# A change to a kernel

A Trainium2 kernel in raw Bass. Each change is traced through the code before it is run; then its result is given, and at the end why.

## The inputs

From the reference program:

~~~python
D_MODEL = 1024
BATCH = 1
SEQ = 512
DEPTH = 2
CHUNK = 64
Q_BLOCK = 128
HEAD_DIM = 64
A_HEADS = D_MODEL // HEAD_DIM
A_KV_HEADS = 4
IDX_HEADS = 8
IDX_DIM = 64
TOPK_MAX = 256
B_HEADS = D_MODEL // HEAD_DIM
D_FF = 4 * D_MODEL
ROPE_THETA = 10000.0
EPS = 1e-6
N_A = DEPTH // 2
N_B = DEPTH - N_A
A_Q = A_HEADS * HEAD_DIM
A_KV = A_KV_HEADS * HEAD_DIM
A_QI = IDX_HEADS * IDX_DIM
A_IN = A_Q + 2 * A_KV + A_QI + IDX_DIM + IDX_HEADS
A_SPLITS = [A_Q, A_Q + A_KV, A_Q + 2 * A_KV, A_Q + 2 * A_KV + A_QI, A_Q + 2 * A_KV + A_QI + IDX_DIM]
B_QK = B_HEADS * HEAD_DIM
B_KV_IN = 2 * B_QK + B_HEADS
N_MIXERS = 2
N_ATTN_LAYERS = (DEPTH + N_MIXERS - 1) // N_MIXERS
N_GMLP_LAYERS = DEPTH // N_MIXERS
N_HEADS = D_MODEL // HEAD_DIM
N_KV_HEADS = N_HEADS // 4
KV_GROUP = N_HEADS // N_KV_HEADS
Q_WIDTH = N_HEADS * HEAD_DIM
KV_WIDTH = N_KV_HEADS * HEAD_DIM
QKV_WIDTH = Q_WIDTH + 2 * KV_WIDTH
ROPE_PAIRS_AXIS = HEAD_DIM // 4
GRID_W = 64
GMLP_FFN = 6 * D_MODEL
N_MOD = 6
def setup_inputs(seed=0):
    out = dict(first_inputs(seed))
    for name, value in second_inputs(seed + 1).items():
        if name != "x":
            out[name + "_2"] = value
    return out
def setup_inputs(seed=0):
    import zlib
    import numpy as np
    out = dict(_drawn_inputs(seed))
    spreads = {}
    factors = {'g_attn_a': 3.299,
     'g_kv': 8.0,
     'g_attn_b': 8.0,
     'g_mlp': 4.682,
     'g_final': 5.289,
     'norm1_g_2': 2.997,
     'attn_q_norm_g_2': 8.0,
     'attn_k_norm_g_2': 8.0,
     'gmlp_b_in_2': 63.414,
     'gmlp_ln_g_2': 40.637,
     'gmlp_ln_b_2': 200.0,
     'gmlp_b_s_2': 43.427,
     'norm2_g_2': 8.0}
    for name, (base, spread) in spreads.items():
        noise = np.random.default_rng([zlib.crc32(name.encode()), seed]).standard_normal(out[name].shape)
        drawn = base * np.exp(spread * noise) if base else spread * noise
        out[name] = __import__('jax').numpy.asarray(drawn.astype(out[name].dtype))
    for name, factor in factors.items():
        out[name] = (out[name] * factor).astype(out[name].dtype)
    return out
~~~

## The kernel

This version passes the check below. Parts that the changes do not touch are left out, as marked.

~~~python
from contextlib import ExitStack
import numpy as np
import concourse.bass as bass
from concourse import mybir
ALU = mybir.AluOpType
ACT_F = mybir.ActivationFunctionType
F32 = mybir.dt.float32
F32R = mybir.dt.float32r
P = 128
S = 512
D = 1024
NT = S // P
KC = D // P
UC = 256
EPS = 1e-6
BIG = 1e30
USED = -3e38
SHUT = -1e38
STAGE = 99
class Engine:
    def __init__(self, sem):
        self.sem, self.count, self.seen, self.eng = sem, 0, {}, None
    def wait(self, waits):
        for sem, value in flat(waits):
            if self.seen.get(sem.name, 0) < value:
                self.seen[sem.name] = value
                self.eng.wait_ge(sem, value)
    def __call__(self, issue, *waits, inc=True):
        self.wait(waits)
        done = issue(self.eng)
        if not inc:
            return None
        done.then_inc(self.sem, 1)
        self.count += 1
        return (self.sem, self.count)
    def last(self):
        return (self.sem, self.count)
class Loader(Engine):
    def __init__(self):
        self.at, self.seen, self.eng = {}, {}, None
    def load(self, sem, issue, *waits):
        self.wait(waits)
        issue(self.eng).then_inc(sem, 16)
        self.at[sem.name] = self.at.get(sem.name, 0) + 16
        return (sem, self.at[sem.name])
def flat(waits):
    for w in waits:
        if w is None:
            continue
        if isinstance(w, tuple) and len(w) == 2 and isinstance(w[1], int):
            yield w
        else:
            yield from flat(w)
class Buf:
    def __init__(self, ap, free=()):
        self.ap, self.ready, self.free = ap, [], list(free)
class Split:
    def __init__(self, hi, lo, free=()):
        self.hi, self.lo = hi, lo
        self.ready = [[] for _ in range(KC)]
        self.free = list(free)
def program(nc, t, consts, out):
    with ExitStack() as ctx:
        PE, ACT, DVE, POOL = (Engine(ctx.enter_context(nc.semaphore(n))) for n in ("pe", "act", "dve", "pool"))
        SP, ACTQ = Loader(), Loader()
        for engine, issuer in ((PE, nc.tensor), (ACT, nc.scalar), (DVE, nc.vector), (POOL, nc.gpsimd), (SP, nc.sync), (ACTQ, nc.scalar)):
            engine.eng = issuer
        body(nc, ctx, t, consts, out, PE, ACT, DVE, POOL, SP, ACTQ)
def body(nc, ctx, t, consts, out, PE, ACT, DVE, POOL, SP, ACTQ):
    def sem(name):
        return ctx.enter_context(nc.semaphore(name))
    def sb(name, shape, dt=F32, stack=ctx):
        return stack.enter_context(nc.sbuf_tensor(name, shape, dt))
    banks = [Buf(ctx.enter_context(nc.psum_tensor(f"bank{i}", [P, 512], F32))) for i in range(8)]
    HT = sb("HT", [P, KC, S])
    h_ready = [[] for _ in range(KC)]
    X = Split(sb("Xhi", [P, KC, S], F32R), sb("Xlo", [P, KC, S], F32R))
    NRAW, NSP = 2, 2
    raw = [Buf(sb(f"raw{i}", [P, KC, UC])) for i in range(NRAW)]
    raw_sem = [sem(f"raw_in{i}") for i in range(NRAW)]
    whi = [sb(f"whi{i}", [P, KC, UC], F32R) for i in range(NSP)]
    wlo = [sb(f"wlo{i}", [P, KC, UC], F32R) for i in range(NSP)]
    wfree = [[] for _ in range(NSP)]
    tmp = [Buf(sb(f"tmp{i}", [P, S])) for i in range(4)]
    held = [Buf(sb(f"held{i}", [P, S])) for i in range(3)]
    rstd = Buf(sb("rstd", [P, S]))
    rope = [None]
    ident = sb("ident", [P, P])
    ones = sb("ones", [P, P])
    mean = sb("mean", [P, P])
    head_mean = sb("head_mean", [P, P])
    perm = [sb(f"perm{i}", [P, P]) for i in range(2)]
    one_hot = sb("one_hot", [P, 16])
    eps = sb("eps", [P, 1])
    V1 = sb("V1", [P, 114])
    V2 = sb("V2", [P, 96])
    bf = sb("bf", [P, 16])
    cond = sb("cond", [P, 3, KC])
    MOD = [sb(f"MOD{i}", [P, 48]) for i in range(2)]
    GM = sb("GM", [P, 4, KC])
    acc = [Buf(sb(f"acc{i}", [P, UC])) for i in range(2)]
    stats = sb("stats", [P, 6, 4])
    stat = [Buf(stats[:, i, :]) for i in range(6)]
    bst = sb("bst", [P, NT, 6, 6])
    mv = sb("mv", [P, NT, 2])
    rsv = sb("rsv", [P, NT])
    nmr = sb("nmr", [P, NT])
    tmp_at = [0]
    def scratch():
        b = tmp[tmp_at[0] % len(tmp)]
        tmp_at[0] += 1
        return b
    held_at = [0]
    def hold():
        b = held[held_at[0] % len(held)]
        held_at[0] += 1
        return b
    later = []
    def defer(n, fn):
        later.append([n, fn])
    def tick(force=False):
        for item in later:
            item[0] -= 1
        while True:
            due = [item for item in later if force or item[0] <= 0]
            if not due:
                return
            later.remove(due[0])
            due[0][1]()
    s_const = sem("const_in")
    def const(dst, name):
        src = consts[name]
        return SP.load(s_const, lambda e, dst=dst, src=src: e.dma_start(dst, src))
    s_ident = sem("ident_in")
    i_in = SP.load(s_ident, lambda e: e.dma_start(ident[:], consts["ident"]))
    DVE(lambda e: e.memset(mean[:], 1.0 / D))
    DVE(lambda e: e.memset(ones[:], 1.0))
    d_const = DVE(lambda e: e.memset(eps[:], EPS))
    s_vec = sem("vec_in")
    def phase_end():
        return [PE.last(), ACT.last(), DVE.last(), POOL.last()]
    def block_of(w, r0, c0, n):
        return w[r0:r0 + D, c0:c0 + n].rearrange("(c p) n -> p c n", p=P)
    plan = []
    def plan_cols(name, w, c0, n, r0=0):
        for c in range(c0, c0 + n, UC):
            k = min(UC, c0 + n - c)
            plan.append((name, block_of(w, r0, c, k), k))
# ... lines 149 to 151 left out
        def up_g(g):
            plan_cols(name + "u", up, g * D, D)
        def down_g(g):
            plan_cols(name + "d", down, 0, D, r0=g * D)
# ... lines 156 to 196 left out
    def load_next():
        n = loaded[0]
        if n >= len(plan):
            return
        name, src, k = plan[n]
        k = UC if name == "ada" else k
        place = raw[n % NRAW]
        loads[n] = SP.load(raw_sem[n % NRAW], lambda e, place=place, src=src, k=k: e.dma_start(place.ap[:, :, 0:k], src), place.free)
        place.free = []
        loaded[0] += 1
    gemm_no = [0]
    def split_next():
        while split_at[0] < len(plan):
            n = split_at[0]
            split_at[0] += 1
            if n >= loaded[0]:
                load_next()
            name, _, k = plan[n]
            place = raw[n % NRAW]
            if name == "ada":
                ada_unit(place, loads[n], *k)
                load_next()
                continue
            slot = gemm_no[0] % NSP
            gemm_no[0] += 1
            hi, lo = whi[slot], wlo[slot]
            ready = []
            for c0, c1 in ((0, KC // 2), (KC // 2, KC)):
                a = ACT(lambda e: e.activation(hi[:, c0:c1, 0:k], place.ap[:, c0:c1, 0:k], ACT_F.Copy), loads[n], wfree[slot])
                p = POOL(lambda e: e.tensor_tensor(
                    lo[:, c0:c1, 0:k], place.ap[:, c0:c1, 0:k], hi[:, c0:c1, 0:k].bitcast(F32), ALU.subtract), a, wfree[slot])
                ready += [[a, p]] * (KC // 2)
            place.free = [p]
            splits[n] = (name, slot, ready)
            load_next()
            return
    def ada_unit(place, arrived, layer, col):
# ... lines 234 to 238 left out
        place.free = [tok]
        a.ready = [tok]
        def sums():
            b = banks[7]
            for j in range(2):
                m = PE(lambda e, j=j: e.matmul(b.ap[:, j:j + 1], a.ap[:, j * P:(j + 1) * P], ones[:, 0:1], start=True, stop=True),
                       a.ready, b.free)
            a.free = [m]
            d = DVE(lambda e: e.tensor_tensor(MOD[layer][:, col:col + 2], b.ap[:, 0:2],
                                              V2[:, layer * 48 + col:layer * 48 + col + 2], ALU.add), m, v2_ready)
            b.free = [d]
            mod_ready[layer] = [d]
        defer(3, sums)
    current = []
    def unit(name):
        while used[0] not in splits:
            if plan[used[0]][0] == "ada" and used[0] < split_at[0]:
                used[0] += 1
                continue
            split_next()
        n = used[0]
        used[0] += 1
        got, slot, ready = splits.pop(n)
        assert got == name, (got, name)
        return slot, ready
    gb = [0]
    def gemm_bank():
        b = banks[gb[0] % 4]
        gb[0] += 1
        return b
    def gemm_fm(name, x, n_cols, evac):
        at = 0
        while at < n_cols:
            slot, ready = unit(name)
            split_next()
            k = min(UC, n_cols - at)
            for j in range(0, k, P):
                m_cols = min(P, k - j)
                b = gemm_bank()
                n = 0
                for c in range(KC):
                    for w, v in ((whi, x.hi), (whi, x.lo), (wlo, x.hi)):
                        m = PE(lambda e, w=w, v=v, c=c, j=j, n=n, b=b, m_cols=m_cols: e.matmul(
                            b.ap[0:m_cols, :], w[slot][:, c, j:j + m_cols], v[:, c, :], start=(n == 0), stop=(n == 3 * KC - 1)),
                            ready[c], b.free, x.ready[c], inc=(n == 3 * KC - 1))
                        n += 1
                x.free = [m]
                wfree[slot] = [m]
                tick()
                evac((at + j) // P, b, m)
            at += k
    def gemm_tm(name, x, n_cols, evac):
        at = 0
        while at < n_cols:
            slot, ready = unit(name)
            split_next()
            k = min(UC, n_cols - at)
            for i in range(NT):
                b = gemm_bank()
                n = 0
                for c in range(KC):
                    for v, w in ((x.hi, whi), (x.hi, wlo), (x.lo, whi)):
                        m = PE(lambda e, w=w, v=v, c=c, i=i, n=n, b=b, k=k: e.matmul(
                            b.ap[:, 0:k], v[:, c, i * P:(i + 1) * P], w[slot][:, c, 0:k], start=(n == 0), stop=(n == 3 * KC - 1)),
                            ready[c], b.free, x.ready[c], inc=(n == 3 * KC - 1))
                        n += 1
                x.free = [m]
                wfree[slot] = [m]
                tick()
                evac(i, at, k, b, m)
            at += k
    def to_split(full, ready, x, c):
        a = ACT(lambda e: e.activation(x.hi[:, c, :], full, ACT_F.Copy), ready, x.free)
        d = (POOL if c % 3 == 1 else DVE)(lambda e: e.tensor_tensor(x.lo[:, c, :], full, x.hi[:, c, :].bitcast(F32), ALU.subtract), a)
        x.ready[c] = [a, d]
        return d
    def square(c):
        b, q = banks[6], hold()
        a = ACT(lambda e: e.activation(q.ap[:], HT[:, c, :], ACT_F.Square), h_ready[c], q.free)
        def add():
            q.free = [PE(lambda e: e.matmul(b.ap[:], mean[:], q.ap[:], start=(c == 0), stop=(c == KC - 1)), a, b.free, d_const)]
        defer(1, add)
    def mean_square():
        tick(force=True)
        b, m = banks[6], PE.last()
        a = ACT(lambda e: e.activation(rstd.ap[:], b.ap[:], ACT_F.Sqrt, bias=eps[:, 0:1]), m, rstd.free)
        b.free = [a]
        d = DVE(lambda e: e.reciprocal(rstd.ap[:], rstd.ap[:]), a)
        rstd.ready = [d]
    def normed(x, gain, shift, ready):
        for c in range(KC):
            q = scratch()
            d = DVE(lambda e, q=q, c=c: e.scalar_tensor_tensor(q.ap[:], HT[:, c, :], gain[:, c:c + 1], rstd.ap[:], ALU.mult, ALU.mult),
                    rstd.ready, ready, q.free)
            if shift is not None:
                d = DVE(lambda e, q=q, c=c: e.tensor_scalar(q.ap[:], q.ap[:], shift[:, c:c + 1], None, ALU.add), d)
            rstd.free = [d]
            q.free = [to_split(q.ap[:], d, x, c)]
    def add_to_h(o, b, m, gate=None, ready=(), last=True):
        if gate is None:
            d = DVE(lambda e: e.tensor_tensor(HT[:, o, :], b.ap[:], HT[:, o, :], ALU.add), m, h_ready[o])
        else:
            d = DVE(lambda e: e.scalar_tensor_tensor(HT[:, o, :], b.ap[:], gate[:, o:o + 1], HT[:, o, :], ALU.mult, ALU.add), m, h_ready[o], ready)
        b.free = [d]
        h_ready[o] = [d]
        if last:
            square(o)
    def mlp(name, gate=None, ready=()):
        with ExitStack() as region:
            free = phase_end()
            H = [Split(sb(f"{name}Hhi{i}", [P, KC, S], F32R, region), sb(f"{name}Hlo{i}", [P, KC, S], F32R, region), free) for i in range(2)]
            def up(g):
                h = H[g % 2]
                write_after = list(h.free)
                def evac(o, b, m):
                    q, r = scratch(), scratch()
                    a = ACT(lambda e: e.activation(q.ap[:], b.ap[:], ACT_F.Relu), m, q.free)
                    b.free = [a]
                    a2 = ACT(lambda e: e.activation(h.hi[:, o, :], q.ap[:], ACT_F.Square), a, write_after)
                    d = DVE(lambda e: e.tensor_tensor(r.ap[:], q.ap[:], q.ap[:], ALU.mult), a, r.free)
                    q.free = [a2, d]
                    d = DVE(lambda e: e.tensor_tensor(h.lo[:, o, :], r.ap[:], h.hi[:, o, :].bitcast(F32), ALU.subtract), a2, d, write_after)
                    r.free = [d]
                    h.ready[o] = [a2, d]
                gemm_fm(name + "u", X, D, evac)
            def down(g):
                gemm_fm(name + "d", H[g % 2], D, lambda o, b, m: add_to_h(o, b, m, gate, ready, g == 3 and name != "m3"))
            for f, g in ((up, 0), (up, 1), (down, 0), (up, 2), (down, 1), (up, 3), (down, 2), (down, 3)):
                f(g)
    rb = [0]
    def rotate(src, ready, p, rows, done):
        b, CS = banks[4], rope[0]
        rb[0] += 1
        m = PE(lambda e: e.matmul(b.ap[0:rows, :], perm[p][0:rows, 0:rows], src.ap[0:rows, :], start=True, stop=True), ready, b.free, c_ready)
        r = scratch()
        d = DVE(lambda e: e.tensor_tensor(r.ap[0:rows, :], b.ap[0:rows, :], CS.ap[0:rows, 1, :], ALU.mult), m, r.free, CS.ready)
        b.free = [d]
        q = POOL(lambda e: e.tensor_tensor(src.ap[0:rows, :], src.ap[0:rows, :], CS.ap[0:rows, 0, :], ALU.mult), m, ready, CS.ready)
        d = done(src, r, [d, q])
        src.free, r.free = [d], [d]
    def add_into(dst, ready_list, on=None):
        def done(x1, x2, ready):
            d = (on or DVE)(lambda e: e.tensor_tensor(dst, x1.ap[:], x2.ap[:], ALU.add), ready)
            ready_list.append(d)
            return d
        return done
    def add_twice(dsts, ready_list):
        def done(x1, x2, ready):
            for i, dst in enumerate(dsts):
                for half in range(2):
                    d = DVE(lambda e, i=i, half=half, dst=dst: e.tensor_tensor(
                        dst[64 * half:64 * half + 64, :], x1.ap[64 * i:64 * i + 64, :], x2.ap[64 * i:64 * i + 64, :], ALU.add), ready)
            ready_list.append(d)
            return d
        return done
    def copy_out(b, m, rows=P):
        q = hold()
        a = ACT(lambda e: e.activation(q.ap[0:rows, :], b.ap[0:rows, :], ACT_F.Copy), m, q.free)
        b.free = [a]
        return q, a
    def attention(heads_q, heads_k, heads_v, mask, width, extra, ready, x, PB, PT):
        scale = 0.125
        steps = [(h, i) for h in range(16) for i in range(NT)]
        prob = {}
        write_after = list(x.free)
        def scores(n):
            h, i = steps[n]
            w = width(i)
            b, pb, st = banks[n % 3], PB[n % len(PB)], stat[n % len(stat)]
            q, k = heads_q(h, i), heads_k(h, w)
            e2 = extra(h, i, w) if extra else None
            m = PE(lambda e: e.matmul(b.ap[:, 0:w], q, k, start=True, stop=e2 is None), ready, b.free)
            if e2:
                l2, r2, tok = e2
                m = PE(lambda e: e.matmul(b.ap[:, 0:w], l2, r2, start=False, stop=True), tok)
                extra_free(h, m)
            mk = mask(i, w) if mask else None
            if mk is not None:
                d = DVE(lambda e: e.tensor_tensor_reduce(pb.ap[:, 0:w], b.ap[:, 0:w], mk, -scale, 3e38, ALU.add, ALU.min, st.ap[:, 0:1]),
                        m, pb.free, st.free)
            else:
                d = DVE(lambda e: e.tensor_scalar(pb.ap[:, 0:w], b.ap[:, 0:w], -scale, None, ALU.mult, ALU.min, accum_out=st.ap[:, 0:1]),
                        m, pb.free, st.free)
            b.free = [d]
            a = ACT(lambda e: e.activation(pb.ap[:, 0:w], pb.ap[:, 0:w], ACT_F.Exp, bias=st.ap[:, 0:1], scale=-1.0, accum_out=st.ap[:, 1:2]), d)
            d = DVE(lambda e: e.reciprocal(st.ap[:, 2:3], st.ap[:, 1:2]), a)
            g = DVE(lambda e: e.tensor_scalar(pb.ap[:, 0:w], pb.ap[:, 0:w], st.ap[:, 2:3], None, ALU.mult), d)
            st.free = [g]
            prob[n] = g
        def turn(n):
            h, i = steps[n]
            w = width(i)
            b, pb, pt = banks[(3, 4, 7)[n % 3]], PB[n % len(PB)], PT[h % 2]
            for j in range(0, w, P):
                m = PE(lambda e, j=j: e.transpose(b.ap[:, j:j + P], pb.ap[:, j:j + P], ident[:]), prob[n], b.free)
            pb.free = [m]
            dst = pt.ap[:, 0:w // P, i * P:(i + 1) * P]
            src = b.ap[:, 0:w].rearrange("p (j q) -> p j q", q=P)
            if n % 2:
                v = ACT(lambda e: e.activation(dst, src, ACT_F.Copy), m, pt.free)
            else:
                v = DVE(lambda e: e.tensor_copy(dst, src), m, pt.free)
            b.free = [v]
            if i == 0:
                pt.ready = []
            pt.ready.append(v)
        def values(h):
            b, pt = banks[5 + (h // 2) % 2], PT[h % 2]
            o = 64 * (h % 2)
            full = width(0) == S
            for j in range(NT):
                q0 = 0 if full else j * P
                v = heads_v(h, j)
                m = PE(lambda e, j=j, q0=q0, v=v: e.matmul(b.ap[o:o + 64, q0:S], v, pt.ap[:, j, q0:S], start=(j == 0), stop=(j == NT - 1)),
                       pt.ready, b.free)
            pt.free = [m]
            if h % 2:
                c = h // 2
                a = ACT(lambda e: e.activation(x.hi[:, c, :], b.ap[:], ACT_F.Copy), m, write_after)
                d = DVE(lambda e: e.tensor_tensor(x.lo[:, c, :], b.ap[:], x.hi[:, c, :].bitcast(F32), ALU.subtract), a)
                b.free = [d]
                x.ready[c] = [a, d]
        LAG = 4
        for n in range(len(steps) + LAG + 3):
            if LAG <= n < len(steps) + LAG:
                turn(n - LAG)
            if n < len(steps):
                scores(n)
            if n >= LAG + 5 - 1 and (n - LAG - 4) % NT == 0:
                values((n - LAG - 4) // NT)
        values(15)
    extra_hook = [None]
    def extra_free(h, m):
        extra_hook[0](h, m)
    with ExitStack() as region:
        XT = sb("XT", [P, NT, D], F32, region)
        R1 = sb("R1", [114, P], F32, region)
        R2 = sb("R2", [96, P], F32, region)
# ... lines 477 to 479 left out
        VEC = {}
        for name, src, n in (
            ("g_attn_a", t["g_attn_a"][0], 8), ("g_kv", t["g_kv"], 8), ("g_attn_b", t["g_attn_b"][0], 8),
            ("g_mlp0", t["g_mlp"][0], 8), ("g_mlp1", t["g_mlp"][1], 8), ("g_final", t["g_final"], 8),
            ("n1_0", t["norm1_g_2"][0], 8), ("n1_1", t["norm1_g_2"][1], 8), ("n2_0", t["norm2_g_2"][0], 8),
            ("n2_1", t["norm2_g_2"][1], 8), ("c", t["c_2"][0], 8), ("b_in", t["gmlp_b_in_2"][0, 0:3072], 24),
        ):
            v = ACTQ.load(s_vec, lambda e, row=row, n=n, src=src: e.dma_start(R1[row:row + n, :], src.rearrange("(r k) -> r k", k=P)))
            VEC[name] = V1[:, row:row + n]
            row += n
        for name, src in (("qg", t["attn_q_norm_g_2"]), ("kg", t["attn_k_norm_g_2"])):
            for half in range(2):
                v = ACTQ.load(s_vec, lambda e, row=row, half=half, src=src: e.dma_start(R1[row:row + 1, 64 * half:64 * half + 64], src))
            VEC[name] = V1[:, row:row + 1]
            row += 1
        for i in range(2):
# ... lines 496 to 519 left out
        b.free = [d]
        v1_ready = [d]
# ... lines 522 to 524 left out
        b.free = [d]
        v2_ready.append(d)
        mean_square()
        normed(X, VEC["g_attn_a"], None, [v1_ready, h_ready])
        a = ACT(lambda e: e.activation(cond[:, 0, :], VEC["c"], ACT_F.Exp, scale=-1.0), v1_ready)
        d = DVE(lambda e: e.tensor_scalar(cond[:, 0, :], cond[:, 0, :], 1.0, None, ALU.add), a)
        d = DVE(lambda e: e.reciprocal(cond[:, 1, :], cond[:, 0, :]), d)
        d = DVE(lambda e: e.tensor_tensor(cond[:, 2, :], cond[:, 1, :], VEC["c"], ALU.mult), d)
        cond_ready.append(d)
    s_rope = sem("rope_in")
    with ExitStack() as region:
        free = phase_end()
        Q = sb("QA", [P, KC, S], F32, region)
        K2 = [sb(f"KA{i}", [P, S], F32, region) for i in range(4)]
        V = sb("VA", [P, NT, 256], F32, region)
        PB = [Buf(sb(f"PA{i}", [P, S], F32, region), free) for i in range(5)]
        PT = [Buf(sb(f"PTA{i}", [P, NT, S], F32, region), free) for i in range(2)]
        QI = sb("QI", [P, 4, S], F32, region)
        KI = sb("KI", [P, S], F32, region)
        WI = sb("WI", [P, NT, 8], F32, region)
        SC = [Buf(sb(f"SC{i}", [P, S], F32, region), free) for i in range(3)]
        SC2 = Buf(sb("SCW", [P, S], F32, region), free)
        top = Buf(sb("top", [P, 8], F32, region), free)
        M = [sb(f"MA{i}", [P, (i + 1) * P], F32, region) for i in range(NT)]
        rope[0] = Buf(sb("rope_a", [P, 2, S], F32, region))
        rope[0].ready = [SP.load(s_rope, lambda e: e.dma_start(rope[0].ap[:], consts["rope_a"]))]
        i_ready, a_ready = [free], []
        DVE(lambda e: e.memset(M[0][:], 0.0), free)
        mask_ready = [DVE(lambda e: e.memset(M[0][0:64, 64:128], -BIG), DVE.last())]
        def evac_qi(o, b, m):
            q, a = copy_out(b, m)
            defer(1, lambda: rotate(q, a, 0, P, add_into(QI[:, o, :], i_ready)))
        DVE(lambda e: e.memset(top.ap[:], 0.0), free)
        gemm_fm("qi", X, 512, evac_qi)
        def evac_ki(o, b, m):
            q, a = copy_out(b, m, 72)
            bw = banks[6]
            def finish():
                for i in range(NT):
                    mt = PE(lambda e, i=i: e.transpose(bw.ap[:, 8 * i:8 * i + 8], q.ap[64:72, i * P:(i + 1) * P], ident[64:72, 64:72]), a, bw.free)
                w = DVE(lambda e: e.tensor_scalar(WI[:], bw.ap[:, 0:32].rearrange("p (i h) -> p i h", h=8),
                                                  8 ** -0.5 * 64 ** -0.5, None, ALU.mult), mt)
                bw.free = [w]
                i_ready.append(w)
                rotate(q, [a, mt], 0, 64, lambda x1, x2, rdy: ki_add(x1, x2, rdy))
            def ki_add(x1, x2, rdy):
                for half in range(2):
                    d = DVE(lambda e, half=half: e.tensor_tensor(KI[64 * half:64 * half + 64, :], x1.ap[0:64, :], x2.ap[0:64, :], ALU.add), rdy)
                i_ready.append(d)
                return d
            defer(1, finish)
        gemm_fm("ki", X, 72, evac_ki)
        def evac_qa(o, b, m):
            q, a = copy_out(b, m)
            defer(1, lambda: rotate(q, a, 0, P, add_into(Q[:, o, :], a_ready, POOL)))
            select_some(9)
        def select():
            for i in range(1, NT):
                w = (i + 1) * P
                s = SC[i - 1]
                for h in range(8):
                    b = banks[5 + h % 3]
                    o = 64 * (h % 2)
                    m = PE(lambda e, h=h, o=o, i=i, w=w: e.matmul(b.ap[:, 0:w], QI[o:o + 64, h // 2, i * P:(i + 1) * P], KI[o:o + 64, 0:w],
                                                         start=True, stop=True), i_ready, b.free)
                    q = scratch()
# ... lines 591 to 611 left out
        def select_some(n):
            if selecting[0] is None:
                selecting[0] = select()
            for _ in range(n):
                next(selecting[0], None)
        gemm_fm("qa", X, 1024, evac_qa)
        def evac_ka(o, b, m):
            q, a = copy_out(b, m)
            defer(1, lambda: rotate(q, a, 0, P, add_twice([K2[2 * o], K2[2 * o + 1]], a_ready)))
            select_some(9)
        gemm_fm("ka", X, 256, evac_ka)
        def evac_va(i, at, k, b, m):
            a = ACT(lambda e: e.activation(V[:, i, at:at + k], b.ap[:, 0:k], ACT_F.Copy), m, free)
            b.free = [a]
            a_ready.append(a)
            select_some(5)
        gemm_tm("va", X, 256, evac_va)
        tick(force=True)
        select_some(1000)
        attention(
            lambda h, i: Q[64 * (h % 2):64 * (h % 2) + 64, h // 2, i * P:(i + 1) * P],
            lambda h, w: K2[h // 4][64 * (h % 2):64 * (h % 2) + 64, 0:w],
            lambda h, j: V[:, j, 64 * (h // 4):64 * (h // 4) + 64],
            lambda i, w: M[i][:, 0:w], lambda i: (i + 1) * P, None, [a_ready, mask_ready], X, PB, PT)
        gemm_fm("oa", X, 1024, lambda o, b, m: add_to_h(o, b, m))
        tick(force=True)
        end_of_a = phase_end()
    if STAGE >= 2:
        mean_square()
        normed(X, VEC["g_mlp0"], None, [v1_ready, h_ready])
        mlp("m0")
        tick(force=True)
    if STAGE >= 3:
        with ExitStack() as region:
            mean_square()
            free = phase_end()
            Q = sb("QB", [P, KC, S], F32, region)
            K = sb("KB", [P, KC, S], F32, region)
            V = sb("VB", [P, NT, D], F32, region)
            PB = [Buf(sb(f"PBB{i}", [P, S], F32, region), free) for i in range(5)]
            PT = [Buf(sb(f"PTB{i}", [P, NT, S], F32, region), free) for i in range(2)]
            tsum = sb("tsum", [P, S], F32, region)
            LF = sb("LF", [P, 4, NT * 16], F32, region)
            CK = sb("CK", [P, S], F32, region)
            CQ = sb("CQ", [P, S], F32, region)
            MH = [Buf(sb(f"MH{i}", [P, S], F32, region), free) for i in range(2)]
            s_tsum = sem("tsum_in")
            tri = sb("tri", [P, S], F32, region)
            SP.load(s_tsum, lambda e: e.dma_start(tri[:], consts["tri"]), end_of_a)
            tsum_in = SP.load(s_tsum, lambda e: e.dma_start(tsum[:], consts["tsum"]), end_of_a)
            DVE(lambda e: e.memset(CK[:], 0.0), free)
            for o in (32, 96):
                DVE(lambda e: e.memset(CK[o:o + 16, :], 1.0), DVE.last())
            DVE(lambda e: e.memset(CQ[:], 0.0), free)
            for o in (0, 64):
                c_set = DVE(lambda e: e.memset(CQ[o:o + 16, :], 1.0), DVE.last())
            normed(X, VEC["g_kv"], None, [v1_ready, h_ready])
            f_ready, b_ready = [], [free]
            def evac_f(i, at, k, b, m):
                d = DVE(lambda e: e.tensor_tensor(LF[:, 0, 16 * i:16 * i + 16], b.ap[:, 0:16], bf[:], ALU.add), m, free)
                b.free = [d]
                f_ready.append(d)
            gemm_tm("fb", X, 16, evac_f)
            d0 = DVE(lambda e: e.tensor_scalar(LF[:, 1, :], LF[:, 0, :], 0.0, None, ALU.min), f_ready)
            a = ACT(lambda e: e.activation(LF[:, 2, :], LF[:, 0, :], ACT_F.Abs), f_ready)
            a = ACT(lambda e: e.activation(LF[:, 3, :], LF[:, 2, :], ACT_F.Exp, scale=-1.0), a)
            d = DVE(lambda e: e.tensor_scalar(LF[:, 2, :], LF[:, 3, :], 1.0, None, ALU.add), a)
            a = ACT(lambda e: e.activation(LF[:, 3, :], LF[:, 2, :], ACT_F.Ln), d)
            d_lf = DVE(lambda e: e.tensor_tensor(LF[:, 0, :], LF[:, 1, :], LF[:, 3, :], ALU.subtract), a, d0)
            def running_sum():
                b = banks[6]
                for i in range(NT):
                    m = PE(lambda e, i=i: e.matmul(b.ap[0:16, P * i:S], LF[:, 0, 16 * i:16 * i + 16], tsum[:, 0:S - P * i],
                                                   start=(i == 0), stop=(i == NT - 1)), d_lf, tsum_in, b.free)
                for o in (32, 96):
                    a = ACT(lambda e: e.activation(CQ[o:o + 16, :], b.ap[0:16, :], ACT_F.Copy, scale=8.0), m, c_set)
                for o in (0, 64):
                    d = DVE(lambda e: e.tensor_scalar(CK[o:o + 16, :], b.ap[0:16, :], -8.0, None, ALU.mult), m, a)
                b.free = [d]
                b_ready.extend([a, d])
            defer(1, running_sum)
            def keep(dst):
                def evac(o, b, m):
                    a = ACT(lambda e: e.activation(dst[:, o, :], b.ap[:], ACT_F.Copy), m, free)
                    b.free = [a]
                    b_ready.append(a)
                return evac
            gemm_fm("kb", X, 1024, keep(K))
            def evac_vb(i, at, k, b, m):
                a = ACT(lambda e: e.activation(V[:, i, at:at + k], b.ap[:, 0:k], ACT_F.Copy), m, free)
                b.free = [a]
                b_ready.append(a)
            gemm_tm("vb", X, 1024, evac_vb)
            normed(X, VEC["g_attn_b"], None, [v1_ready, h_ready])
            gemm_fm("qb", X, 1024, keep(Q))
            tick(force=True)
            def decay(h, i, w):
                mh, o = MH[h % 2], 64 * (h % 2)
                if i == 0:
                    g = POOL(lambda e: e.tensor_scalar(mh.ap[:], CK[:], one_hot[:, h:h + 1], None, ALU.mult), b_ready, mh.free, c_ready)
                    mh.ready = [g]
                    mh.free = []
                return CQ[o:o + 48, i * P:(i + 1) * P], mh.ap[o:o + 48, 0:w], mh.ready
            def used_decay(h, m):
                MH[h % 2].free = [m]
            extra_hook[0] = used_decay
            attention(
                lambda h, i: Q[64 * (h % 2):64 * (h % 2) + 64, h // 2, i * P:(i + 1) * P],
                lambda h, w: K[64 * (h % 2):64 * (h % 2) + 64, h // 2, 0:w],
                lambda h, j: V[:, j, 64 * h:64 * h + 64],
                lambda i, w: tri[:, 384 - i * P:384 - i * P + w], lambda i: (i + 1) * P, decay, [b_ready, tsum_in], X, PB, PT)
            gemm_fm("ob", X, 1024, lambda o, b, m: add_to_h(o, b, m))
            tick(force=True)
    if STAGE >= 4:
        mean_square()
        normed(X, VEC["g_mlp1"], None, [v1_ready, h_ready])
        mlp("m1")
        tick(force=True)
        mean_square()
        for c in range(KC):
            d = DVE(lambda e, c=c: e.scalar_tensor_tensor(HT[:, c, :], HT[:, c, :], VEC["g_final"][:, c:c + 1], rstd.ap[:], ALU.mult, ALU.mult),
                    rstd.ready, v1_ready, h_ready[c])
            h_ready[c] = [d]
            tick()
            square(c)
        rstd.free = [d]
    gm_ready = []
    def mod_gains(layer):
        for k, norm in ((0, "n1"), (1, "n2")):
            sc = MOD[layer][:, 8 + 24 * k:16 + 24 * k]
            d = DVE(lambda e, sc=sc, k=k, norm=norm: e.scalar_tensor_tensor(GM[:, 2 * layer + k, :], sc, 1.0, VEC[f"{norm}_{layer}"], ALU.add, ALU.mult),
                    mod_ready[layer], v1_ready)
        gm_ready[:] = [d]
    def mod(layer, k):
        return MOD[layer][:, 8 * k:8 * k + 8]
    if STAGE >= 5:
        mod_gains(0)
        mod_gains(1)
        mean_square()
        normed(X, GM[:, 0, :], mod(0, 0), [gm_ready, h_ready])
        with ExitStack() as region:
            free = phase_end()
            rope[0] = Buf(sb("rope_b", [P, 2, S], F32, region))
            rope[0].ready = [SP.load(s_rope, lambda e: e.dma_start(rope[0].ap[:], consts["rope_b"]), free)]
            Q = sb("QC", [P, KC, S], F32, region)
            K2 = [sb(f"KC{i}", [P, S], F32, region) for i in range(4)]
            V = sb("VC", [P, NT, 256], F32, region)
            PB = [Buf(sb(f"PC{i}", [P, S], F32, region), free) for i in range(5)]
            PT = [Buf(sb(f"PTC{i}", [P, NT, S], F32, region), free) for i in range(2)]
            a_ready = [free]
            def head_norm(gain, done):
                def evac(o, b, m):
                    q, a = copy_out(b, m)
                    def norm():
                        r = scratch()
                        s = ACT(lambda e: e.activation(r.ap[:], q.ap[:], ACT_F.Square), a, r.free)
                        bm = banks[6]
                        mm = PE(lambda e: e.matmul(bm.ap[:], head_mean[:], r.ap[:], start=True, stop=True), s, bm.free)
                        s = ACT(lambda e: e.activation(r.ap[:], bm.ap[:], ACT_F.Sqrt, bias=eps[:, 0:1]), mm)
                        bm.free = [s]
                        d = DVE(lambda e: e.reciprocal(r.ap[:], r.ap[:]), s)
                        d = DVE(lambda e: e.scalar_tensor_tensor(q.ap[:], q.ap[:], gain, r.ap[:], ALU.mult, ALU.mult), d)
                        r.free = [d]
                        defer(1, lambda: rotate(q, d, 1, P, done(o)))
                    defer(1, norm)
                return evac
            gemm_fm("kc", X, 256, head_norm(VEC["kg"], lambda o: add_twice([K2[2 * o], K2[2 * o + 1]], a_ready)))
            def evac_vc(i, at, k, b, m):
                a = ACT(lambda e: e.activation(V[:, i, at:at + k], b.ap[:, 0:k], ACT_F.Copy), m, free)
                b.free = [a]
                a_ready.append(a)
            gemm_tm("vc", X, 256, evac_vc)
            gemm_fm("qc", X, 1024, head_norm(VEC["qg"], lambda o: add_into(Q[:, o, :], a_ready)))
            tick(force=True)
            attention(
                lambda h, i: Q[64 * (h % 2):64 * (h % 2) + 64, h // 2, i * P:(i + 1) * P],
                lambda h, w: K2[h // 4][64 * (h % 2):64 * (h % 2) + 64, 0:w],
                lambda h, j: V[:, j, 64 * (h // 4):64 * (h // 4) + 64],
                None, lambda i: S, None, a_ready, X, PB, PT)
            gemm_fm("oc", X, 1024, lambda o, b, m: add_to_h(o, b, m, mod(0, 2)))
            tick(force=True)
    if STAGE >= 6:
        mean_square()
        normed(X, GM[:, 1, :], mod(0, 3), [gm_ready, h_ready])
        mlp("m2", mod(0, 5))
        tick(force=True)
    if STAGE >= 7:
        mean_square()
        normed(X, GM[:, 2, :], mod(1, 0), [gm_ready, h_ready])
        with ExitStack() as region:
            free = phase_end()
            VT = sb("VT", [P, NT, 3072], F32, region)
# ... lines 804 to 806 left out
            with ExitStack() as sub:
# ... lines 808 to 820 left out
                    def turn_now():
                        b = banks[4 + k % 2]
                        for g in range(4):
                            m = PE(lambda e: e.transpose(b.ap[:, g * P:(g + 1) * P], w.ap[:, g * P:(g + 1) * P], ident[:]), ld, b.free)
                        w.free = [m]
                        d = DVE(lambda e: e.tensor_copy(wsT[:, 4 * k:4 * k + 4, :].rearrange("p g q -> p (g q)"), b.ap[:]), m, free)
                        b.free = [d]
                        turned.append(d)
# ... lines 829 to 831 left out
                v_ready = [[] for _ in range(NT)]
                def evac_gv(i, at, k, b, m):
                    d = DVE(lambda e: e.tensor_tensor(VT[:, i, at:at + k], b.ap[:, 0:k], row_a.ap[:, at:at + k], ALU.add), m, row_a.ready)
                    b.free = [d]
                    a = ACT(lambda e: e.activation(VT[:, i, at:at + k], VT[:, i, at:at + k], ACT_F.Gelu), d)
                    v_ready[i].append(a)
                    if at % 512:
                        s = DVE(lambda e, f=at // 512: e.bn_stats(bst[:, i, f, :], VT[:, i, 512 * f:512 * f + 512]), v_ready[i])
                        v_ready[i] = [s]
# ... lines 841 to 856 left out
            Y = Split(sb("Yhi", [P, KC, S], F32R, region), sb("Ylo", [P, KC, S], F32R, region), free)
# ... lines 858 to 880 left out
                def evac_gu(o, b, m, g=g, write_after=write_after):
                    q = hold()
                    j = 8 * g + o
                    a = ACT(lambda e: e.activation(q.ap[:], b.ap[:], ACT_F.Gelu, bias=VEC["b_in"][:, j:j + 1]), m, q.free)
                    b.free = [a]
                    defer(2, lambda: mix(j, q, a, write_after))
# ... lines 887 to 894 left out
        tick(force=True)
    s_out = sem("out_done")
    with ExitStack() as region:
        free = phase_end()
        O = sb("O", [P, NT, D], F32, region)
        for i in range(NT):
# ... lines 901 to 913 left out
            o_done = SP.load(s_out, lambda e, i=i: e.dma_start(out[0, i * P:(i + 1) * P, :], O[:, i, :]), vs)
    SP.wait([o_done])
def shape_constants():
    f = np.float32
# ... lines 918 to 921 left out
    rope_a = np.stack([np.tile(c, (4, 1)), np.concatenate([-s, s, -s, s])], 1)
# ... lines 923 to 938 left out
    one_hot = np.tile(np.eye(32, 16, dtype=f), (4, 1))
# ... lines 940 to 944 left out
def kernel(**inputs):
# ... lines 946 to 951 left out
    for name in inputs:
        a = _np.ascontiguousarray(inputs[name])
        arrays[f"in_{name}"] = a
        t[name] = nc.dram_tensor(f"in_{name}", a.shape, _mybir.dt.from_np(a.dtype), kind="ExternalInput").ap()
    for name, a in shape_constants().items():
        a = _np.ascontiguousarray(a)
        arrays[f"const_{name}"] = a
        consts[name] = nc.dram_tensor(f"const_{name}", a.shape, _mybir.dt.from_np(a.dtype), kind="ExternalInput").ap()
    out = nc.dram_tensor("out_0", (1, S, D), F32, kind="ExternalOutput").ap()
# ... lines 961 to 964 left out
~~~

## The check

Each version is built for the chip and then run in the instruction-level simulator with its race detector on. The run must end, and the outputs must be finite and agree with the reference within bounds. A version can fail by a data race, a semaphore race, a deadlock, NaN or inf, wrong values, a read of memory that it has not written, or a refusal by the build. The simulator fills memory that was never written with NaN and refuses most reads of bytes that still belong to an earlier tile. The race detector takes semaphore waits and drains, with what follows from them, as order. Queue order serves between TensorE's matmuls and transposes, except in the row-tile case below; on another engine it does not order a compute instruction's write after an earlier compute instruction's read, whatever the distance. It also counts as data races, when nothing orders them, two engines on one PSUM bank and 32-partition quadrant, reads included; two matmuls from different row tiles of one tiling mode into one bank and quadrant; and two Pool instructions in which different Q7 cores both read or both write the same 16 partitions, the cores being counted from each operand's start partition. A wait on an engine's compute instruction covers its earlier compute instructions. Most reads of SBUF or PSUM bytes last written under another tensor's name are refused, padding included.

## Change 1, to the kernel above

~~~diff
--- before.py
+++ after.py
@@ -87,7 +87,8 @@
     rope = [None]
     ident = sb("ident", [P, P])
     ones = sb("ones", [P, P])
-    mean = sb("mean", [P, P])
+    mean = sb("mean", [P, 1])
+    rcol = sb("rcol", [P, 2 * NT])
     head_mean = sb("head_mean", [P, P])
     perm = [sb(f"perm{i}", [P, P]) for i in range(2)]
     one_hot = sb("one_hot", [P, 16])
@@ -266,8 +267,11 @@
         b = banks[gb[0] % 4]
         gb[0] += 1
         return b
-    def gemm_fm(name, x, n_cols, evac):
+    def gemm_fm(name, x, n_cols, evac, first=False):
         at = 0
+        if first:
+            gemm_fm_first(name, x, evac)
+            at = UC
         while at < n_cols:
             slot, ready = unit(name)
             split_next()
@@ -287,6 +291,23 @@
                 tick()
                 evac((at + j) // P, b, m)
             at += k
+    def gemm_fm_first(name, x, evac):
+        slot, ready = unit(name)
+        split_next()
+        pair = [gemm_bank(), gemm_bank()]
+        for c in range(KC):
+            for j, b in enumerate(pair):
+                for n, (w, v) in enumerate(((whi, x.hi), (whi, x.lo), (wlo, x.hi))):
+                    m = PE(lambda e: e.matmul(b.ap[:], w[slot][:, c, j * P:(j + 1) * P], v[:, c, :],
+                                              start=(c == 0 and n == 0), stop=(c == KC - 1 and n == 2)),
+                           ready[c], b.free, x.ready[c], inc=(c == KC - 1 and n == 2))
+                    if m:
+                        b.ready = [m]
+        x.free = [m]
+        wfree[slot] = [m]
+        for j, b in enumerate(pair):
+            tick()
+            evac(j, b, b.ready)
     def gemm_tm(name, x, n_cols, evac):
         at = 0
         while at < n_cols:
@@ -307,33 +328,55 @@
                 tick()
                 evac(i, at, k, b, m)
             at += k
-    def to_split(full, ready, x, c):
-        a = ACT(lambda e: e.activation(x.hi[:, c, :], full, ACT_F.Copy), ready, x.free)
-        d = (POOL if c % 3 == 1 else DVE)(lambda e: e.tensor_tensor(x.lo[:, c, :], full, x.hi[:, c, :].bitcast(F32), ALU.subtract), a)
-        x.ready[c] = [a, d]
-        return d
     def square(c):
         b, q = banks[6], hold()
         a = ACT(lambda e: e.activation(q.ap[:], HT[:, c, :], ACT_F.Square), h_ready[c], q.free)
         def add():
-            q.free = [PE(lambda e: e.matmul(b.ap[:], mean[:], q.ap[:], start=(c == 0), stop=(c == KC - 1)), a, b.free, d_const)]
+            for i in range(NT):
+                m = PE(lambda e: e.matmul(b.ap[:, i:i + 1], q.ap[:, i * P:(i + 1) * P], mean[:], start=(c == 0 and i == 0),
+                                          stop=(c == KC - 1 and i == NT - 1), skip_group_check=True), a, b.free, d_const)
+            q.free = [m]
         defer(1, add)
     def mean_square():
         tick(force=True)
         b, m = banks[6], PE.last()
-        a = ACT(lambda e: e.activation(rstd.ap[:], b.ap[:], ACT_F.Sqrt, bias=eps[:, 0:1]), m, rstd.free)
+        a = ACT(lambda e: e.activation(rcol[:, 0:NT], b.ap[:, 0:NT], ACT_F.Sqrt, bias=eps[:, 0:1]), m)
+        d = DVE(lambda e: e.reciprocal(rcol[:, NT:2 * NT], rcol[:, 0:NT]), a)
+        for i in range(NT):
+            m = PE(lambda e: e.matmul(b.ap[:, i * P:(i + 1) * P], rcol[:, NT + i:NT + i + 1].to_broadcast([P, P]), ident[:],
+                                      start=True, stop=True), a, d, i_in)
+        a = ACT(lambda e: e.activation(rstd.ap[:], b.ap[:], ACT_F.Copy), m, rstd.free)
         b.free = [a]
-        d = DVE(lambda e: e.reciprocal(rstd.ap[:], rstd.ap[:]), a)
-        rstd.ready = [d]
+        rstd.ready = [a]
     def normed(x, gain, shift, ready):
+        def first(c):
+            q = scratch()
+            d = DVE(lambda e: e.scalar_tensor_tensor(q.ap[:], HT[:, c, :], gain[:, c:c + 1], rstd.ap[:], ALU.mult, ALU.mult),
+                    rstd.ready, ready, q.free)
+            rstd.free = [d]
+            if shift is None:
+                a = ACT(lambda e: e.activation(x.hi[:, c, :], q.ap[:], ACT_F.Copy), d, x.free)
+            else:
+                a = ACT(lambda e: e.activation(x.hi[:, c, :], q.ap[:], ACT_F.Identity, bias=shift[:, c:c + 1]), d, x.free)
+            q.free = [a]
+            return c, q, d, a
+        def second(c, q, d, a):
+            hi, lo = x.hi[:, c, :].bitcast(F32), x.lo[:, c, :]
+            if shift is not None:
+                p = DVE(lambda e: e.scalar_tensor_tensor(lo, q.ap[:], shift[:, c:c + 1], hi, ALU.add, ALU.subtract), a)
+            elif c % 3 == 1:
+                p = POOL(lambda e: e.tensor_tensor(lo, q.ap[:], hi, ALU.subtract), d, a)
+            else:
+                p = DVE(lambda e: e.tensor_tensor(lo, q.ap[:], hi, ALU.subtract), a)
+            q.free = [p]
+            x.ready[c] = [a, p]
+        behind = None
         for c in range(KC):
-            q = scratch()
-            d = DVE(lambda e, q=q, c=c: e.scalar_tensor_tensor(q.ap[:], HT[:, c, :], gain[:, c:c + 1], rstd.ap[:], ALU.mult, ALU.mult),
-                    rstd.ready, ready, q.free)
-            if shift is not None:
-                d = DVE(lambda e, q=q, c=c: e.tensor_scalar(q.ap[:], q.ap[:], shift[:, c:c + 1], None, ALU.add), d)
-            rstd.free = [d]
-            q.free = [to_split(q.ap[:], d, x, c)]
+            now = first(c)
+            if behind:
+                second(*behind)
+            behind = now
+        second(*behind)
     def add_to_h(o, b, m, gate=None, ready=(), last=True):
         if gate is None:
             d = DVE(lambda e: e.tensor_tensor(HT[:, o, :], b.ap[:], HT[:, o, :], ALU.add), m, h_ready[o])
@@ -360,7 +403,7 @@
                     d = DVE(lambda e: e.tensor_tensor(h.lo[:, o, :], r.ap[:], h.hi[:, o, :].bitcast(F32), ALU.subtract), a2, d, write_after)
                     r.free = [d]
                     h.ready[o] = [a2, d]
-                gemm_fm(name + "u", X, D, evac)
+                gemm_fm(name + "u", X, D, evac, first=(g == 0))
             def down(g):
                 gemm_fm(name + "d", H[g % 2], D, lambda o, b, m: add_to_h(o, b, m, gate, ready, g == 3 and name != "m3"))
             for f, g in ((up, 0), (up, 1), (down, 0), (up, 2), (down, 1), (up, 3), (down, 2), (down, 3)):
@@ -421,7 +464,11 @@
                         m, pb.free, st.free)
             b.free = [d]
             a = ACT(lambda e: e.activation(pb.ap[:, 0:w], pb.ap[:, 0:w], ACT_F.Exp, bias=st.ap[:, 0:1], scale=-1.0, accum_out=st.ap[:, 1:2]), d)
-            d = DVE(lambda e: e.reciprocal(st.ap[:, 2:3], st.ap[:, 1:2]), a)
+            prob[n] = a
+        def divide(n):
+            w = width(steps[n][1])
+            pb, st = PB[n % len(PB)], stat[n % len(stat)]
+            d = DVE(lambda e: e.reciprocal(st.ap[:, 2:3], st.ap[:, 1:2]), prob[n])
             g = DVE(lambda e: e.tensor_scalar(pb.ap[:, 0:w], pb.ap[:, 0:w], st.ap[:, 2:3], None, ALU.mult), d)
             st.free = [g]
             prob[n] = g
@@ -464,6 +511,8 @@
                 turn(n - LAG)
             if n < len(steps):
                 scores(n)
+            if 1 <= n < len(steps) + 1:
+                divide(n - 1)
             if n >= LAG + 5 - 1 and (n - LAG - 4) % NT == 0:
                 values((n - LAG - 4) // NT)
         values(15)
@@ -555,7 +604,7 @@
             q, a = copy_out(b, m)
             defer(1, lambda: rotate(q, a, 0, P, add_into(QI[:, o, :], i_ready)))
         DVE(lambda e: e.memset(top.ap[:], 0.0), free)
-        gemm_fm("qi", X, 512, evac_qi)
+        gemm_fm("qi", X, 512, evac_qi, first=True)
         def evac_ki(o, b, m):
             q, a = copy_out(b, m, 72)
             bw = banks[6]
@@ -659,13 +708,14 @@
             tri = sb("tri", [P, S], F32, region)
             SP.load(s_tsum, lambda e: e.dma_start(tri[:], consts["tri"]), end_of_a)
             tsum_in = SP.load(s_tsum, lambda e: e.dma_start(tsum[:], consts["tsum"]), end_of_a)
-            DVE(lambda e: e.memset(CK[:], 0.0), free)
+            normed(X, VEC["g_kv"], None, [v1_ready, h_ready])
+            POOL(lambda e: e.memset(CK[:], 0.0), free, POOL.last())
             for o in (32, 96):
-                DVE(lambda e: e.memset(CK[o:o + 16, :], 1.0), DVE.last())
-            DVE(lambda e: e.memset(CQ[:], 0.0), free)
+                POOL(lambda e: e.memset(CK[o:o + 16, :], 1.0), POOL.last())
+            POOL(lambda e: e.memset(CQ[:], 0.0), POOL.last())
             for o in (0, 64):
-                c_set = DVE(lambda e: e.memset(CQ[o:o + 16, :], 1.0), DVE.last())
-            normed(X, VEC["g_kv"], None, [v1_ready, h_ready])
+                c_set = POOL(lambda e: e.memset(CQ[o:o + 16, :], 1.0), POOL.last())
+            POOL.wait([c_set])
             f_ready, b_ready = [], [free]
             def evac_f(i, at, k, b, m):
                 d = DVE(lambda e: e.tensor_tensor(LF[:, 0, 16 * i:16 * i + 16], b.ap[:, 0:16], bf[:], ALU.add), m, free)
@@ -703,7 +753,7 @@
                 b_ready.append(a)
             gemm_tm("vb", X, 1024, evac_vb)
             normed(X, VEC["g_attn_b"], None, [v1_ready, h_ready])
-            gemm_fm("qb", X, 1024, keep(Q))
+            gemm_fm("qb", X, 1024, keep(Q), first=True)
             tick(force=True)
             def decay(h, i, w):
                 mh, o = MH[h % 2], 64 * (h % 2)
@@ -775,7 +825,7 @@
                         defer(1, lambda: rotate(q, d, 1, P, done(o)))
                     defer(1, norm)
                 return evac
-            gemm_fm("kc", X, 256, head_norm(VEC["kg"], lambda o: add_twice([K2[2 * o], K2[2 * o + 1]], a_ready)))
+            gemm_fm("kc", X, 256, head_norm(VEC["kg"], lambda o: add_twice([K2[2 * o], K2[2 * o + 1]], a_ready)), first=True)
             def evac_vc(i, at, k, b, m):
                 a = ACT(lambda e: e.activation(V[:, i, at:at + k], b.ap[:, 0:k], ACT_F.Copy), m, free)
                 b.free = [a]
~~~

### Trace

1. Hunks in order.
- `mean` becomes [128,1]; new `rcol` [128,8].
- `gemm_fm` gains `first`; `gemm_fm_first` interleaves two banks among 0 to 3 over c.
- `to_split` is removed.
- `square`: four matmuls into bank 6, columns 0 to 3.
- `mean_square`: Sqrt and reciprocal in `rcol`, four broadcast matmuls into bank 6, ACT copy to `rstd`.
- `normed`: split into `first`/`second`, using `tmp`, `x.hi`, `x.lo`.
- `mlp` up(0), "qi", "qb", "kc" use `first=True`.
- `attention`: `divide(n)` is split off `scores`.
- Stage 3: `normed` moves up; the `CK`/`CQ` memsets move to POOL.

2. `to_split` removal. The printed caller was the old `normed`. The lines of `mix` are left out, so another call cannot be checked.

3. `gemm_fm_first`. The lambdas run at once inside `__call__`, so late binding does no harm. Each bank gets 24 matmuls, `start` at c=0,n=0 and `stop` at c=7,n=2. The groups sit in different banks, so neither start clears the other's bits. `m` is None except at c=7,n=2; the last `m` is bank j=1's token, and it becomes `x.free` and `wfree[slot]`. `b.free` is waited for on each matmul. `evac(j, b, b.ready)` passes a list; `flat` unpacks it, and the printed evacs use it only as a wait. For "kc", `at = UC` = 256 = n_cols, so the loop is skipped and one unit is consumed as before; "qi" consumes 1+1. Plan order is kept.

4. `square` accumulation. c=0,i=0 has `start=True`. The Trainium skill, PSUM — Partial Sum Buffer, states that a first matmul clears the written-bits of the whole bank on the quadrants it writes, and that one start followed by groups in disjoint columns works. The output covers 128 partitions, so columns 1 to 3 at c=0 find clear bits and overwrite; c=1 to 7 accumulate. Result: b[p,i] = mean square of token 128i+p. Shapes: lhsT [128,128], rhs [128,1], out [128,1], fp32, the same form as `sums`. Does another start land in bank 6 mid-group? `sums` uses bank 7; `head_norm`, `finish`, `running_sum` and `select` are finished before the gemm that calls `square`; `values` is issued before it. The c order follows the defer order. The first callers near lines 496 to 519 are left out.

5. `mean_square`, bank 6. ACT Sqrt waits `PE.last()`, a token covering every `add`. The broadcast matmuls wait `a, d, i_in`, so the overwrite follows ACT's read. out[m,n] = Σk rcol[k,4+i]·ident[k,n] = rcol[n,4+i]: token 128i+n in column 128i+n on all partitions, the old layout. Each has `start=True` and overwrites its own 128 columns; the cleared bits leave earlier data intact. The stationary operand has free step 0 and steps partitions through dim 0; whether the builder accepts it the Trainium skill does not say. The Copy waits the last matmul and `rstd.free`, and `b.free = [a]` guards the next `add`.

6. `rcol` reuse across calls. Does the next Sqrt overwrite `rcol[:,0:4]` before the old reciprocal read? The new Sqrt waits `PE.last()`, which covers the old broadcast matmuls, which waited `d`. The new reciprocal waits the new `a`, which follows those PE reads of columns 4 to 7. Both halves are written before being read.

7. `normed`. `scratch()` rotates four tiles; first(c) takes slot c mod 4 relative to the start, and second(c−4) has already set `q.free = [p]`; `p` waited `a`, so ACT's read is covered. The write of `x.hi` waits `d, x.free`; the write of `x.lo` waits `a` and inherits `x.free`. `rstd.free` ends as the last `d`. With a shift, hi = round(q+shift) and lo = (q+shift)−hi; any rounding difference between engines is absorbed in lo. ACT reads `shift` after `d`, which waited `gm_ready`, which waited `mod_ready`. An Identity with F32R output and pointer bias is new; both operands are SBUF, starting at partition 0. DVE inputs all start at partition 0.

8. Does the final-norm loop race with the new `rstd` writer? The next Copy waits `rstd.free = [d]`. In stage 3 the second `normed` reuses `rstd.ready`, and `x.free` is the last "vb" matmul.

9. `divide`. Trip n=0: scores(0). n=1: scores(1), divide(0). n=4: turn(0) waits `prob[0]` = g, set at n=1. n=64: divide(63); turn(63) at n=67. The reciprocal waits the Exp token, and the multiply waits the reciprocal. `pb` slot n mod 5: scores(5) waits `pb.free` from turn(0) at n=4. `stat` slot n mod 6: scores(6) waits `st.free` from divide(0). All tokens are set before use.

10. POOL memsets, mutual order. The moved `normed` issues POOL work (c=1,4,7) after `free` was taken; the first memset waits `free, POOL.last()`. Each later memset waits `POOL.last()`, and `POOL.wait([c_set])` holds later Pool instructions until the last memset completes. The `CK[32:48]` writes, counted from their own start partition, use a different core from the full-tile memset, yet each pair has a wait, as does any later Pool work. `free` also orders them after the region's earlier tenants.

11. Removed same-engine order on `CK`/`CQ`. In `running_sum`, ACT writes `CQ[32:48]`, `CQ[96:112]` waiting `m, c_set`. DVE writes `CK[0:16]`, `CK[64:80]` waiting `m, a`; `a` waited `c_set`, which covers all six memsets. `decay` reads `CK` on POOL after `b_ready`; the PE read of `CQ` waits `mh.ready`, which follows `b_ready`. The chain is complete.

12. Moved `normed` against region memory. It touches only `X`, `HT`, `tmp`, `rstd`. `x.free` there is the last X-reading matmul of "m0". The writes of `LF` and `K` wait `free` and a matmul. The tensor sizes shrink by 512−4−32 bytes per partition.

13. Deferred work under the new tick pattern. `gemm_fm_first` calls `tick()` once before each evac, as the old loop did. With "kc": evac(0) holds held a, tick runs norm(0), evac(1) holds the next tile; rotate(0) follows at the next tick. The Python sequence of `hold` and `defer` is unchanged; only PE issue position moves. Deadlock: both groups wait only on `ready`, `x.ready` and `b.free`, all issued earlier in program order.

14. Weighing. No printed access lacks an order, and the arithmetic matches the old layout. The riskiest new access is the overwrite of bank 6 by the broadcast matmuls, closed by the waits `a, d, i_in`, with the four-column accumulation closed by `start=(c == 0 and i == 0)`. The remaining risks are a build refusal of the step-0 stationary operand or of the F32R Identity, and unseen callers. The forecast is a pass.

Verdict before the run: it passes the check (chance of passing: 66 in 100).

### Result

The version passed the check.

## Why change 1 passed

A near version failed with a data race:

~~~text
RaceCondition: Serialization hazard (Pool instruction with Q7 core 0 writing SBUF partitions 64-79 then Pool instruction with Q7 core 4 writing SBUF partitions 64-79): the earlier instruction is Pool instruction #135 and engine Pool is only synchronized with Pool instructions through #134 when the current instruction issues; two Q7 cores both reading, or both writing, the same 16 SBUF partitions at the same time can corrupt data and hang the Pool engine (seen on trn2 hardware). Make the Pool engine wait for the earlier instruction's completion before it issues the current one.
Earlier instruction:
[cut]
~~~

From that version to this one:

~~~diff
--- before.py
+++ after.py
@@ -716,4 +716,5 @@
             for o in (0, 64):
                 c_set = POOL(lambda e: e.memset(CQ[o:o + 16, :], 1.0), POOL.last())
+            POOL.wait([c_set])
             f_ready, b_ready = [], [free]
             def evac_f(i, at, k, b, m):
~~~

The weakest place is the move of the `CK`/`CQ` memsets to POOL. The last one, `memset(CQ[o:o + 16, :], 1.0)` with o = 64, writes partitions 64-79. The message counts cores from the operand's start partition, so core 0 does this write. An instruction over all 128 partitions writes the same partitions with core 4.

The message's rule forbids two Q7 cores writing the same 16 partitions unless the earlier instruction has completed; it names partitions, not tensors. Instruction #135 is this memset: its own `POOL.last()` wait covers its predecessor, #134, and the one added line, which waits for its token, removes the fault. The later instruction is likely the `lo[:, c0:c1, 0:k]` subtract in `split_next`, which waits only on `a, wfree[slot]`.

Each memset waits `POOL.last()`, which orders it behind its predecessor but orders nothing after the last one. `POOL.wait([c_set])` closes that gap, and it is the one line the near version lacks. Before the change these memsets ran on DVE.

The Trainium skill, GPSIMD Engine Reference, agrees that consecutive Pool instructions are no barrier between cores. The message says that the effect was seen on trn2 hardware; the versions here were run only in the simulator.

The trace in hindsight. Step 10 decided it: it counted cores from the start partition and named `POOL.wait([c_set])` as holding later Pool work. Step 14 ranked the bank 6 overwrite as riskiest; the near run points to the Pool memsets.

Step 12 is false in "touches only `X`, `HT`, `tmp`, `rstd`": `normed` also reads `V1` through `VEC["g_kv"]`, ordered by `v1_ready`, so the verdict stands.

Steps 2 and 4 rested on left-out lines. The pass settles that no executed call to `to_split` remains, and that the build and simulator accept the `to_broadcast([P, P])` stationary operand and the Identity with F32R output.

To carry over. When partial-partition writes such as `CQ[64:80]` move to the Pool engine, check the Pool instruction after the last one, whatever tensor it writes. A chain of `POOL.last()` waits orders each write behind the earlier ones only, so a next Pool instruction in which a different Q7 core writes the same 16 partitions needs a wait that covers the last write, or an explicit drain, ahead of it.
